# A change to a kernel

A Trainium2 kernel in Tile for eight cores. Each change is traced through the code before it is run; then its result is given, and at the end why.

## The inputs

From the reference program:

~~~python
D_MODEL = 2048
BATCH = 1
SEQ = 256
DEPTH = 1
N_MEM = 256
D_MIX = D_MODEL
D_CONV = 3 * D_MIX // 8
D_POOL = 3 * D_MIX // 8
D_XATT = D_MIX // 4
CONV_HEAD_DIM = 128
CONV_HEADS = D_CONV // CONV_HEAD_DIM
CONV_WIDTH = 3
POOL_WINDOWS = (2, 4, 8, 16)
POOL_GROUPS = len(POOL_WINDOWS)
POOL_GROUP_DIM = D_POOL // POOL_GROUPS
XATT_HEADS = 4
XATT_HEAD_DIM = D_XATT // XATT_HEADS
D_FF = ((8 * D_MODEL // 3 + 255) // 256) * 256
FFN_CONV_WIDTH = 3
D_IN = 3 * D_CONV + D_POOL + D_XATT
EPS = 1e-6
kernel_name = "hybrid_conv_pool_memxattn_block"
_drawn_inputs = setup_float32
def setup_float32(seed: int = 0) -> dict:
    key = jax.random.key(0)
    ks = jax.random.split(key, 18)
    f32 = jnp.float32
    nrm = lambda k, shape, scale: (jax.random.normal(k, shape, f32) * scale)
    gain = lambda k, shape: 1.0 + 0.05 * jax.random.normal(k, shape, f32)
    L = DEPTH
    return {
        "x": jax.random.normal(ks[0], (BATCH, SEQ, D_MODEL), f32),
        "mem": jax.random.normal(ks[1], (BATCH, N_MEM, D_MODEL), f32),
        "g_mix": gain(ks[2], (L, D_MODEL)),
        "g_mem": gain(ks[3], (L, D_MODEL)),
        "w_in": nrm(ks[4], (L, D_MODEL, D_IN), D_MODEL ** -0.5),
        "conv_w": nrm(ks[5], (L, CONV_WIDTH, D_CONV), CONV_WIDTH ** -0.5),
        "pool_w": nrm(ks[6], (L, POOL_GROUPS, POOL_GROUP_DIM, POOL_GROUP_DIM), POOL_GROUP_DIM ** -0.5),
        "pool_scale": gain(ks[7], (L, D_POOL)),
        "w_kv": nrm(ks[8], (L, D_MODEL, 2 * D_XATT), D_MODEL ** -0.5),
        "w_out": nrm(ks[9], (L, D_MIX, D_MODEL), D_MIX ** -0.5),
        "g_ffn": gain(ks[10], (L, D_MODEL)),
        "w_up": nrm(ks[11], (L, D_MODEL, 2 * D_FF), D_MODEL ** -0.5),
        "ffn_conv_w": nrm(ks[12], (L, FFN_CONV_WIDTH, 2 * D_FF), FFN_CONV_WIDTH ** -0.5),
        "ffn_conv_b": nrm(ks[13], (L, 2 * D_FF), 0.01),
        "w_down": nrm(ks[14], (L, D_FF, D_MODEL), D_FF ** -0.5),
        "g_final": gain(ks[15], (D_MODEL,)),
    }
def setup_float32(seed=0):
    import zlib
    import numpy as np
    out = dict(_drawn_inputs(seed))
    spreads = {}
    factors = {'g_mem': 8.0, 'ffn_conv_b': 22.53, 'pool_scale': 7.343, 'g_ffn': 4.476}
    for name, (base, spread) in spreads.items():
        noise = np.random.default_rng([zlib.crc32(name.encode()), seed]).standard_normal(out[name].shape)
        drawn = base * np.exp(spread * noise) if base else spread * noise
        out[name] = __import__('jax').numpy.asarray(drawn.astype(out[name].dtype))
    for name, factor in factors.items():
        out[name] = (out[name] * factor).astype(out[name].dtype)
    return out
def setup_inputs():
    return {k: jnp.asarray(v).astype(jnp.bfloat16) for k, v in setup_float32(0).items()}
~~~

## The kernel

This version passes the check below.

~~~python
import math
import numpy as np
import concourse.bass as bass
from concourse import mybir
from concourse.libnrt import PhysicalAddress, logical_to_physical_core_id, get_dma_mask_from_physical
from concourse.kernels.custom_comms.operand import DstId, remote_transfer
BF = mybir.dt.bfloat16
F32 = mybir.dt.float32
ACTF = mybir.ActivationFunctionType
ALU = mybir.AluOpType
AX = mybir.AxisListType
EPS = 1e-6
S, D, NF = 256, 2048, 704
SCALE = 1.0 / math.sqrt(128.0)
WINDOWS = (2, 4, 8, 16)
def input_shard_spec():
    q = ("core_b", "hbm")
    c8 = ("core_b", "hbm", "core_a")
    r8 = ("core_a", "core_b", "hbm")
    return {
        "x": (None, None, q),
        "mem": (None, None, q),
        "w_in": (None, q, None),
        "w_kv": (None, q, None),
        "w_out": (None, None, c8),
        "w_down": (None, None, c8),
        "g_ffn": (None, c8),
        "g_final": (c8,),
        "g_mix": (None, q),
        "g_mem": (None, q),
        "conv_w": (None, None, r8),
        "pool_scale": (None, r8),
        "pool_w": (None, ("core_a", "core_b"), None, "hbm"),
    }
def _pool_consts():
    p = np.zeros((4, 256, 256), np.float32)
    for g, k in enumerate(WINDOWS):
        for t in range(256):
            lo = max(0, t - k + 1)
            p[g, lo:t + 1, t] = 1.0 / (t + 1 - lo)
            p[g, t, t] -= 1.0
    return np.concatenate([p[:, :128, :], p[:, 128:, 128:]], axis=2)
def _np_bf16(a):
    import ml_dtypes
    return a.astype(ml_dtypes.bfloat16)
def kernel(tc, ins, outs):
    nc = tc.nc
    out = outs[0]
    ident_d = nc.inline_tensor(_np_bf16(np.eye(128, dtype=np.float32)))
    pool_d = nc.inline_tensor(_np_bf16(_pool_consts()))
    SEMS = 18
    pid = nc.sync.partition_id()
    qa = pid // 4
    with tc.sbuf_pool(name="sb", bufs=1) as sb, tc.psum_pool(name="ps", bufs=8) as pp:
        def t(shape, dt=BF, name=None):
            return sb.tile(shape, dt, name=name)
        def ps(shape, dt=F32):
            return pp.tile(shape, dt, tag="ps", name="ps")
        sa_cm = tc.sbuf_pool(name="sa", bufs=1)
        sa = sa_cm.__enter__()
        def ta(shape, dt=BF, name=None):
            return sa.tile(shape, dt, name=name)
        rKV = t([128, 4, 516], name="rKV")
        rQ = t([128, 4, 134], name="rQ")
        rCV = t([128, 4, 576], name="rCV")
        rPV = t([128, 4, 384], name="rPV")
        eATT = t([128, 8, 128], name="eATT")
        eCV = t([96, 8, 256], name="eCV")
        ePL = t([96, 8, 256], name="ePL")
        eX = [t([128, 8, 256], name=f"eX{c}") for c in range(2)]
        eSQ = t([8, 256], F32, name="eSQ")
        eA = [t([128 if i < 5 else 64, 8, 256], name=f"eA{i}") for i in range(6)]
        eO = [t([128, 8, 258], name=f"eO{i}") for i in range(2)]
        sKV = t([128, 2, 516], name="sKV")
        sQ = t([128, 4, 134], name="sQ")
        sCV = t([128, 4, 576], name="sCV")
        sPV = t([128, 2, 384], name="sPV")
        shared = [rKV, rQ, rCV, rPV, eATT, eCV, ePL, *eX, eSQ, *eA, *eO]
        SP = nc.sync
        gates = {}
        def gate(name, *dmas):
            gates.setdefault(name, []).extend(dmas)
        def release(name, inst):
            for d in gates.pop(name):
                tc.add_manual_dep(d.ins, inst.ins.name, mybir.DependencyInfo(
                    mybir.DependencyClass.Sync, mybir.DependencyReason.DATA), reason="gate")
        ident = t([128, 128], name="ident")
        nc.scalar.dma_start(out=ident[:], in_=ident_d[:, :])
        memt = ta([128, 2, 512], name="memt")
        SP.dma_start(out=memt[:], in_=ins["mem"][0].rearrange("(t p) d -> p t d", p=128))
        xt = ta([128, 2, 512], name="xt")
        nc.scalar.dma_start(out=xt[:], in_=ins["x"][0].rearrange("(t p) d -> p t d", p=128))
        wkv = ta([128, 4, 512], name="wkv")
        kvd = ins["w_kv"][0].rearrange("(k p) f -> p k f", p=128)
        SP.dma_start(out=wkv[:, :, 0:256], in_=kvd[:, :, bass.ds(qa * 256, 256)])
        SP.dma_start(out=wkv[:, :, 256:512], in_=kvd[:, :, bass.ds(qa * 256 + 512, 256)])
        wind = ins["w_in"][0].rearrange("(k p) f -> p k f", p=128)
        wq = ta([128, 4, 256], name="wq")
        SP.dma_start(out=wq[:], in_=wind[:, :, bass.ds(qa * 256 + 3072, 256)])
        wcv = ta([128, 3, 4, 384], name="wcv")
        for i, off in enumerate((768, 1536, 0)):
            SP.dma_start(out=wcv[:, i], in_=wind[:, :, bass.ds(qa * 384 + off, 384)])
        wpv = ta([128, 4, 384], name="wpv")
        SP.dma_start(out=wpv[:], in_=wind[:, :, bass.ds(qa * 384 + 2304, 384)])
        vA = t([14, 128], name="vA")
        nc.vector.memset(vA[:], 0.0)
        r4 = lambda ap: ap[0].rearrange("(k p) -> k p", p=128)
        PQ = nc.gpsimd
        PQ.dma_start(out=vA[0:4, :], in_=r4(ins["g_mem"]))
        PQ.dma_start(out=vA[4:8, :], in_=r4(ins["g_mix"]))
        PQ.dma_start(out=vA[8:10, :], in_=r4(ins["g_ffn"]))
        PQ.dma_start(out=vA[10:13, 0:96], in_=ins["conv_w"][0])
        PQ.dma_start(out=vA[13:14, 0:96], in_=ins["pool_scale"][:, :])
        pcst = t([128, 384], name="pcst")
        pcd = pool_d[:, :, :].rearrange("g p f -> p g f")
        SP.dma_start(out=pcst[:].unsqueeze(1), in_=pcd[:, bass.ds(pid // 2, 1), :])
        pw = t([96, 2, 96], name="pw")
        SP.dma_start(out=pw[:], in_=ins["pool_w"][0, 0].rearrange("(k p) f -> p k f", p=96))
        xown = t([128, 2, 256], name="xown")
        SP.dma_start(out=xown[:], in_=ins["x"][0].rearrange("(t p) d -> p t d", p=128)[:, :, bass.ds(qa * 256, 256)])
        wo96 = t([96, 16, 256], name="wo96")
        wo128 = t([128, 4, 256], name="wo128")
        for lo in (0, 8):
            gate("wo", SP.dma_start(out=wo96[:, lo:lo + 8], in_=ins["w_out"][0, 96 * lo:96 * lo + 768].rearrange("(k p) f -> p k f", p=96)))
        gate("wo", SP.dma_start(out=wo128[:], in_=ins["w_out"][0, 1536:2048].rearrange("(k p) f -> p k f", p=128)))
        wup = [t([128, 8, 1408], name=f"wup{c}") for c in range(2)]
        upd = ins["w_up"][0].rearrange("(j a c p) f -> c p a j f", j=4, a=2, c=2, p=128)
        n = 0
        for lo, hi in ((0, 384), (384, 704)):
            for gv in range(2):
                for c in range(2):
                    for a in range(2):
                        d = SP.dma_start(out=wup[c][:, 4 * a:4 * a + 4, gv * 704 + lo:gv * 704 + hi],
                                         in_=upd[c, :, a, :, bass.ds(pid * 704 + gv * 5632 + lo, hi - lo)])
                        gate(f"up{n}", d)
                        n += 1
        vBall = t([48, 128], name="vBall")
        nc.vector.memset(vBall[:], 0.0)
        fcw = ins["ffn_conv_w"][0]
        fcb = ins["ffn_conv_b"][:, :]
        for gv in range(2):
            off = pid * 704 + gv * 5632
            for src, row, w in ((fcw, gv * 18, 3), (fcb, 36 + gv * 6, 1)):
                for k in range(w):
                    SP.dma_start(out=vBall[row + 6 * k:row + 6 * k + 5, :], in_=src[k, bass.ds(off, 640)].rearrange("(k p) -> k p", p=128))
                    SP.dma_start(out=vBall[row + 6 * k + 5:row + 6 * k + 6, 64 * gv:64 * gv + 64], in_=src[k:k + 1, bass.ds(off + 640, 64)])
        gfin = t([128, 256], name="gfin")
        SP.dma_start(out=gfin[:], in_=ins["g_final"][:].unsqueeze(0).broadcast_to([128, 256]))
        wdm = t([128, 8, 5, 256], name="wdm")
        wdt = t([64, 8, 256], name="wdt")
        wdd = ins["w_down"][0].rearrange("(r k) f -> k r f", r=8)
        for i in range(5):
            gate("down", SP.dma_start(out=wdm[:, :, i, :], in_=wdd[128 * i:128 * i + 128]))
        gate("down", SP.dma_start(out=wdt[:], in_=wdd[640:704]))
        wz = t([128, 512], name="wz")
        nc.vector.memset(wz[:], 0.0)
        pwarm = ps([128, 512])
        def warm(k):
            for _ in range(k):
                nc.tensor.matmul(pwarm[:], wz[:, 0:128], wz[:], start=True, stop=True)
        warm(8)
        nc.scalar.preload_act_table_set("natural_log_exp_and_others")
        epsc = t([128, 1], F32, name="epsc")
        nc.vector.memset(epsc[:], EPS)
        ones_b = t([128, 1], name="ones_b")
        nc.vector.memset(ones_b[:], 1.0)
        ones8 = t([8, 128], F32, name="ones8")
        nc.vector.memset(ones8[:], 1.0)
        with tc.collective(replica_groups=[list(range(8))], shared_outs=[b[:] for b in shared], sems=SEMS) as cc:
            sem = iter(cc.sems)
            def quad(dst, src_of):
                s = next(sem)
                for arm in tc.SwitchCoreId([mybir.EngineType.Pool], n=256):
                    lg, node = arm.logical % 128, arm.node_id_4
                    me_r = lg % 8
                    a, j = me_r // 4, me_r % 4
                    me = logical_to_physical_core_id(lg, node, trn_type="TRN2")
                    tr = []
                    for dj in range(4):
                        other = logical_to_physical_core_id(lg - me_r + 4 * a + dj, node, trn_type="TRN2")
                        full = get_dma_mask_from_physical(me, other)
                        mask = 0xF << (4 * dj)
                        assert full & mask == mask, (lg, node, dj, hex(full))
                        pa = PhysicalAddress.from_phys(other)
                        tr.append(remote_transfer(dst_ids=[DstId(rid=pa.rid, pnc=pa.pnc)], dma_engine_mask=mask,
                                                  remote_sem=s.sem, src=src_of(dj), dst=dst[:, j, :]))
                    cc.remote_dma_fused(tr)
                cc.wait_inc(s, 16, acquire=[dst[:]])
            def allg(dst, src, pat="R p f -> S p R f"):
                s = next(sem)
                inc = cc.remote_dma_broadcast_einops(dst, src, remote_sem=s, repeat=pat)
                cc.wait_inc(s, inc, acquire=[dst])
            pv_ = ps([128, 14], BF)
            nc.tensor.transpose(pv_[:], vA[:], ident[0:14, 0:14])
            vecA = t([128, 14], F32, name="vecA")
            nc.vector.tensor_copy(vecA[:], pv_[:])
            sq_junk = t([128, 512], name="sqj")
            def prep(src, gcol, name):
                ss = t([128, 2], F32, name=name + "ss")
                pT = ps([128, 4, 256], BF)
                for tt in range(2):
                    for k in range(4):
                        nc.tensor.transpose(pT[:, k, tt * 128:tt * 128 + 128], src[:, tt, k * 128:k * 128 + 128], ident[:])
                xT = ta([128, 4, 256], name=name + "T")
                for k in range(4):
                    g = vecA[:, gcol + k:gcol + k + 1]
                    if k % 2:
                        nc.scalar.activation(xT[:, k, :], pT[:, k, :], ACTF.Copy, scale=g)
                    else:
                        nc.vector.tensor_scalar_mul(xT[:, k, :], pT[:, k, :], g)
                for tt in range(2):
                    nc.scalar.activation(sq_junk[:], src[:, tt, :], ACTF.Square, accum_out=ss[:, tt:tt + 1])
                return xT, ss
            def hilo(dst, n, src):
                nc.vector.tensor_copy(dst[:, 0:n], src)
                nc.vector.tensor_tensor(dst[:, n:2 * n], src, dst[:, 0:n], ALU.subtract)
            def proj(xT, w, n, tt):
                p = ps([128, n])
                for k in range(4):
                    nc.tensor.matmul(p[:], xT[:, k, tt * 128:tt * 128 + 128], w[:, k, :], start=k == 0, stop=k == 3)
                return p
            memT, ssm = prep(memt, 0, "mem")
            for tt in range(2):
                p = proj(memT, wkv, 512, tt)
                for h in range(2):
                    o = sKV[:, h, 0:512].rearrange("p (kv t c) -> p kv t c", kv=2, t=2)[:, :, tt, :]
                    i = p[:].rearrange("p (kv h c) -> p kv h c", kv=2, h=2)[:, :, h, :]
                    if h:
                        nc.scalar.copy(o, i)
                    else:
                        nc.vector.tensor_copy(o, i)
            for h in range(2):
                hilo(sKV[:, h, 512:516], 2, ssm[:])
            quad(rKV, lambda dj: sKV[:, dj // 2, :])
            xT, ssx = prep(xt, 4, "x")
            for tt in range(2):
                p = proj(xT, wq, 256, tt)
                for h in range(2):
                    dj = 2 * h + tt
                    if h:
                        nc.scalar.copy(sQ[:, dj, 0:128], p[:, 128 * h:128 * h + 128])
                    else:
                        nc.vector.tensor_copy(sQ[:, dj, 0:128], p[:, 128 * h:128 * h + 128])
                    hilo(sQ[:, dj, 128:132], 2, ssx[:])
                    hilo(sQ[:, dj, 132:134], 1, ssx[:, tt:tt + 1])
            quad(rQ, lambda dj: sQ[:, dj, :])
            for i in range(3):
                for tt in range(2):
                    p = proj(xT, wcv[:, i], 384, tt)
                    o = sCV[:, :, tt * 288 + i * 96:tt * 288 + i * 96 + 96]
                    iv = p[:].rearrange("p (j c) -> p j c", j=4)
                    if tt:
                        nc.scalar.copy(o, iv)
                    else:
                        nc.vector.tensor_copy(o, iv)
            quad(rCV, lambda dj: sCV[:, dj, :])
            for tt in range(2):
                p = proj(xT, wpv, 384, tt)
                o = sPV[:, :, tt * 192:tt * 192 + 192]
                iv = p[:].rearrange("p (h c) -> p h c", h=2)
                if tt:
                    e = nc.scalar.copy(o, iv)
                else:
                    nc.vector.tensor_copy(o, iv)
            release("wo", e)
            release("up0", e)
            quad(rPV, lambda dj: sPV[:, dj // 2, :])
            def rstd_of(aps, name):
                n = sum(ap.shape[2] // 2 for ap in aps)
                r = t([128, n], F32, name=name)
                o = 0
                for ap in aps:
                    m = ap.shape[2] // 2
                    nc.vector.tensor_reduce(r[:, o:o + m], ap.rearrange("p s (h n) -> p n s h", h=2), AX.XY, ALU.add)
                    o += m
                nc.scalar.activation(r[:], r[:], ACTF.Ln, bias=epsc[:], scale=1.0 / D)
                nc.scalar.activation(r[:], r[:], ACTF.Exp, scale=-0.5)
                return r
            rm = rstd_of([rKV[:, :, 512:516]], "rm")
            dm = t([128, 2, 128], name="dm")
            for tt in range(2):
                nc.vector.tensor_scalar_mul(dm[:, tt, :], ident[:], rm[:, tt:tt + 1])
            pk = ps([128, 256])
            for tt in range(2):
                for s in range(4):
                    nc.tensor.matmul(pk[:, tt * 128:tt * 128 + 128], rKV[:, s, tt * 128:tt * 128 + 128], dm[:, tt, :], start=s == 0, stop=s == 3)
            kT = t([128, 256], name="kT")
            nc.scalar.copy(kT[:], pk[:])
            rx = rstd_of([rQ[:, :, 128:132], rQ[:, :, 132:134]], "rx")
            pq = ps([128, 128])
            for s in range(4):
                nc.tensor.matmul(pq[:], rQ[:, s, 0:128], ident[:], start=s == 0, stop=s == 3)
            qT = t([128, 128], name="qT")
            nc.vector.tensor_copy(qT[:], pq[:])
            psc = ps([128, 256])
            nc.tensor.matmul(psc[:], qT[:], kT[:], start=True, stop=True)
            st = t([128, 4], F32, name="st")
            nc.vector.tensor_scalar_mul(st[:, 0:1], rx[:, 2:3], SCALE)
            nc.vector.reduce_max(st[:, 1:2], psc[:], AX.X)
            nc.vector.tensor_scalar(st[:, 1:2], st[:, 1:2], st[:, 0:1], -1.0, ALU.mult, ALU.mult)
            pe = t([128, 256], name="pe")
            nc.scalar.activation(pe[:], psc[:], ACTF.Exp, bias=st[:, 1:2], scale=st[:, 0:1], accum_out=st[:, 2:3])
            nc.vector.reciprocal(st[:, 3:4], st[:, 2:3])
            pn = t([128, 256], name="pn")
            nc.vector.tensor_scalar_mul(pn[:], pe[:], st[:, 3:4])
            pt = ps([128, 2, 128], BF)
            pT = t([128, 2, 128], name="pT")
            for tt in range(2):
                nc.tensor.transpose(pt[:, tt, :], pn[:, tt * 128:tt * 128 + 128], ident[:])
                nc.vector.tensor_scalar_mul(pT[:, tt, :], pt[:, tt, :], rm[:, tt:tt + 1])
            po = ps([128, 128])
            for tt in range(2):
                for s in range(4):
                    nc.tensor.matmul(po[:], rKV[:, s, 256 + tt * 128:256 + tt * 128 + 128], pT[:, tt, :], start=tt + s == 0, stop=tt + s == 4)
            att = t([128, 128], name="att")
            nc.scalar.copy(att[:], po[:])
            allg(eATT[:], att[:])
            dx = t([128, 2, 128], name="dx")
            for tt in range(2):
                nc.vector.tensor_scalar_mul(dx[:, tt, :], ident[:], rx[:, tt:tt + 1])
            pc = []
            for i in range(3):
                p = ps([96, 256])
                for tt in range(2):
                    for s in range(4):
                        nc.tensor.matmul(p[:, tt * 128:tt * 128 + 128], rCV[:, s, tt * 288 + i * 96:tt * 288 + i * 96 + 96], dx[:, tt, :], start=s == 0, stop=s == 3)
                pc.append(p)
            cx = t([96, 256], F32, name="cx")
            nc.scalar.copy(cx[:], pc[1][:])
            u = t([96, 256], F32, name="u")
            nc.vector.tensor_mul(u[:], cx[:], pc[0][:])
            cv = t([96, 256], F32, name="cv")
            nc.scalar.activation(cv[:], u[:], ACTF.Copy, scale=vecA[0:96, 12:13])
            for w in (1, 2):
                nc.vector.scalar_tensor_tensor(cv[:, w:], u[:, :256 - w], vecA[0:96, 12 - w:13 - w], cv[:, w:], ALU.mult, ALU.add)
            cvo = t([96, 256], name="cvo")
            nc.vector.tensor_mul(cvo[:], cv[:], pc[2][:])
            allg(eCV[:], cvo[:])
            pcs = t([128, 384], name="pcs")
            nc.vector.tensor_scalar_mul(pcs[:, 0:256], pcst[:, 0:256], rx[:, 0:1])
            nc.vector.tensor_scalar_mul(pcs[:, 256:384], pcst[:, 256:384], rx[:, 1:2])
            ppo = ps([96, 2, 256])
            for c in range(2):
                for s in range(4):
                    nc.tensor.matmul(ppo[:, c, :], rPV[:, s, c * 96:c * 96 + 96], pcs[:, 0:256], start=s == 0, stop=False)
                for s in range(4):
                    nc.tensor.matmul(ppo[:, c, 128:256], rPV[:, s, 192 + c * 96:192 + c * 96 + 96], pcs[:, 256:384], start=False, stop=s == 3)
            pld = t([96, 2, 256], name="pld")
            nc.vector.tensor_copy(pld[:, 0, :], ppo[:, 0, :])
            nc.scalar.copy(pld[:, 1, :], ppo[:, 1, :])
            pp2 = ps([96, 256])
            for c in range(2):
                nc.tensor.matmul(pp2[:], pw[:, c, :], pld[:, c, :], start=c == 0, stop=c == 1)
            plo = t([96, 256], name="plo")
            e = nc.vector.tensor_scalar_mul(plo[:], pp2[:], vecA[0:96, 13:14])
            for i in (1, 2, 3):
                release(f"up{i}", e)
            allg(ePL[:], plo[:])
            x1r = t([128, 2, 256], name="x1r")
            x1g = t([128, 2, 256], name="x1g")
            x1q = t([128, 2, 256], name="x1q")
            pss = ps([1, 256])
            for c in range(2):
                cs = slice(c * 128, c * 128 + 128)
                p = ps([128, 256])
                for h in range(4):
                    nc.tensor.matmul(p[:], wo128[:, h, cs], eATT[:, 2 * h:2 * h + 2, :].rearrange("p a t -> p (a t)"), start=h == 0, stop=False)
                for tt in range(2):
                    nc.tensor.matmul(p[:, tt * 128:tt * 128 + 128], xown[:, tt, cs], ident[:], start=False, stop=False)
                for r in range(8):
                    nc.tensor.matmul(p[:], wo96[:, r, cs], eCV[:, r, :], start=False, stop=False)
                for r in range(8):
                    nc.tensor.matmul(p[:], wo96[:, 8 + r, cs], ePL[:, r, :], start=False, stop=r == 7)
                e = nc.vector.tensor_scalar_mul(x1g[:, c, :], p[:], vecA[:, 8 + c:9 + c])
                nc.scalar.activation(x1q[:, c, :], p[:], ACTF.Square)
                allg(eX[c][:], x1g[:, c, :])
                nc.tensor.matmul(pss[:], ones_b[:], x1q[:, c, :], start=c == 0, stop=c == 1)
                nc.scalar.copy(x1r[:, c, :], p[:])
            for i in range(4, 16):
                release(f"up{i}", e)
            release("down", e)
            ssr = t([1, 256], F32, name="ssr")
            nc.vector.tensor_copy(ssr[:], pss[:])
            allg(eSQ[:], ssr[:], "R p f -> S (R p) f")
            prs = ps([128, 256])
            nc.tensor.matmul(prs[:], ones8[:], eSQ[:], start=True, stop=True)
            rsb = t([128, 256], F32, name="rsb")
            nc.scalar.activation(rsb[:], prs[:], ACTF.Ln, bias=epsc[:], scale=1.0 / D)
            e = nc.scalar.activation(rsb[:], rsb[:], ACTF.Exp, scale=-0.5)
            with tc.issue_after(e.ins):
                nc.scalar.preload_act_table_set("silu_and_others")
            sa_cm.__exit__(None, None, None)
            sl_cm = tc.sbuf_pool(name="sl", bufs=1, reuse_waits="tile")
            sl = sl_cm.__enter__()
            pB = ps([128, 48], BF)
            nc.tensor.transpose(pB[:], vBall[:], ident[0:48, 0:48])
            vecB = t([128, 48], F32, name="vecB")
            nc.vector.tensor_copy(vecB[:], pB[:])
            vm = t([128, 4], F32, name="vm")
            nc.vector.tensor_add(vm[:, 0:3], vecB[:, 5:18:6], vecB[:, 23:36:6])
            nc.vector.tensor_add(vm[:, 3:4], vecB[:, 41:42], vecB[:, 47:48])
            def vb(gv, w, i):
                if i == 5:
                    return vm[:, w:w + 1]
                c = gv * 18 + w * 6 + i if w < 3 else 36 + gv * 6 + i
                return vecB[:, c:c + 1]
            wmx = [t([128, 8, 128], name=f"wmx{c}") for c in range(2)]
            for c in range(2):
                for gv in range(2):
                    nc.vector.tensor_copy(wmx[c][:, :, gv * 64:gv * 64 + 64], wup[c][:, :, gv * 704 + 640:gv * 704 + 704])
            def up_tile(gv, i):
                p = ps([128, 256])
                for c in range(2):
                    for r in range(8):
                        if i < 5:
                            l = wup[c][:, r, gv * 704 + i * 128:gv * 704 + i * 128 + 128]
                        else:
                            l = wmx[c][:, r, :]
                        nc.tensor.matmul(p[:], l, eX[c][:, r, :], start=c + r == 0, stop=c + r == 8)
                uu = sl.tile([128, 256], F32, name="uu", bufs=3)
                nc.vector.tensor_mul(uu[:], p[:], rsb[:])
                v = sl.tile([128, 256], F32, name="uv", bufs=6)
                nc.scalar.activation(v[:], uu[:], ACTF.Identity, bias=vb(gv, 3, i), scale=vb(gv, 2, i))
                for w in (1, 2):
                    nc.vector.scalar_tensor_tensor(v[:, w:], uu[:, :256 - w], vb(gv, 2 - w, i), v[:, w:], ALU.mult, ALU.add)
                return v
            def finish(i, g, v):
                n = 128 if i < 5 else 64
                sg = sl.tile([128, 256], F32, name="sg", bufs=2)
                e = nc.scalar.activation(sg[0:n, :], g[0:n, :], ACTF.Silu)
                if i == 5:
                    v = sl.tile([64, 256], F32, name="vmix")
                    nc.vector.tensor_copy(v[:], g[64:128, :])
                a = t([n, 256], name=f"a{i}")
                nc.vector.tensor_mul(a[:], sg[0:n, :], v[:])
                allg(eA[i][:], a[:])
                return e
            for tiles in ((0, 1, 2), (5, 3, 4)):
                g = {i: up_tile(0, i) for i in tiles}
                for i in tiles:
                    e = finish(i, g[i], up_tile(1, i) if i < 5 else None)
            with tc.issue_after(e.ins):
                nc.scalar.preload_act_table_set("natural_log_exp_and_others")
            for tt in range(2):
                ts = slice(tt * 128, tt * 128 + 128)
                p = ps([128, 256])
                for c in range(2):
                    nc.tensor.matmul(p[:, c * 128:c * 128 + 128], x1r[:, c, ts], ident[:], start=c == 0, stop=False)
                for i in (0, 1, 2, 5, 3, 4):
                    for r in range(8):
                        w = wdm[:, r, i, :] if i < 5 else wdt[:, r, :]
                        nc.tensor.matmul(p[:], eA[i][:, r, ts], w, start=False, stop=i == 4 and r == 7)
                pay = t([128, 258], name=f"pay{tt}")
                sso = t([128, 1], F32, name=f"sso{tt}")
                nc.scalar.activation(sq_junk[:, 0:256], p[:], ACTF.Square, accum_out=sso[:])
                hilo(pay[:, 256:258], 1, sso[:])
                nc.vector.tensor_mul(pay[:, 0:256], p[:], gfin[:])
                allg(eO[tt][:], pay[:])
                rf = t([128, 1], F32, name=f"rf{tt}")
                nc.vector.tensor_reduce(rf[:], eO[tt][:, :, 256:258], AX.XY, ALU.add)
                nc.scalar.activation(rf[:], rf[:], ACTF.Ln, bias=epsc[:], scale=1.0 / D)
                nc.scalar.activation(rf[:], rf[:], ACTF.Exp, scale=-0.5)
                o = sl.tile([128, 2048], BF, name=f"o{tt}")
                ov = o[:].rearrange("p (j a c) -> p a j c", j=4, a=2)
                for a in range(2):
                    nc.vector.tensor_scalar_mul(ov[:, a], eO[tt][:, 4 * a:4 * a + 4, 0:256], rf[:])
                nc.sync.dma_start(out=out[0, ts, :], in_=o[:])
            sl_cm.__exit__(None, None, None)
~~~

## The check

Each version is built for the chip and then run in the instruction-level simulator with its race detector on. The run must end, and the outputs must be finite and agree with the reference within bounds. A version can fail by a data race, a semaphore race, a deadlock, NaN or inf, wrong values, a read of memory that it has not written, or a refusal by the build. The simulator fills memory that was never written with NaN and refuses most reads of bytes that still belong to an earlier tile. Tile gives a tile its slot at its first write; tiles of one tag take their slots in the order in which the code first writes them, while other ready work may be reordered; a deadlock over slots is found when the kernel is built.

## Change 1, to the kernel above

~~~diff
--- before.py
+++ after.py
@@ -51,7 +51,7 @@
     SEMS = 18
     pid = nc.sync.partition_id()
     qa = pid // 4
-    with tc.sbuf_pool(name="sb", bufs=1) as sb, tc.psum_pool(name="ps", bufs=8) as pp:
+    with tc.sbuf_pool(name="sb", bufs=1) as sb, tc.psum_pool(name="ps", bufs=7) as pp:
         def t(shape, dt=BF, name=None):
             return sb.tile(shape, dt, name=name)
         def ps(shape, dt=F32):
@@ -88,12 +88,20 @@
         nc.scalar.dma_start(out=ident[:], in_=ident_d[:, :])
         memt = ta([128, 2, 512], name="memt")
         SP.dma_start(out=memt[:], in_=ins["mem"][0].rearrange("(t p) d -> p t d", p=128))
-        xt = ta([128, 2, 512], name="xt")
-        nc.scalar.dma_start(out=xt[:], in_=ins["x"][0].rearrange("(t p) d -> p t d", p=128))
+        vG = t([8, 128], name="vG")
+        vA = t([6, 128], name="vA")
+        vB = t([6, 2, 4, 128], name="vB")
+        nc.vector.memset(vB[:], 0.0)
+        nc.vector.memset(vA[:], 0.0)
+        r4 = lambda ap: ap[0].rearrange("(k p) -> k p", p=128)
+        nc.scalar.dma_start(out=vG[0:4, :], in_=r4(ins["g_mem"]))
+        nc.scalar.dma_start(out=vG[4:8, :], in_=r4(ins["g_mix"]))
         wkv = ta([128, 4, 512], name="wkv")
         kvd = ins["w_kv"][0].rearrange("(k p) f -> p k f", p=128)
         SP.dma_start(out=wkv[:, :, 0:256], in_=kvd[:, :, bass.ds(qa * 256, 256)])
         SP.dma_start(out=wkv[:, :, 256:512], in_=kvd[:, :, bass.ds(qa * 256 + 512, 256)])
+        xt = ta([128, 2, 512], name="xt")
+        SP.dma_start(out=xt[:], in_=ins["x"][0].rearrange("(t p) d -> p t d", p=128))
         wind = ins["w_in"][0].rearrange("(k p) f -> p k f", p=128)
         wq = ta([128, 4, 256], name="wq")
         SP.dma_start(out=wq[:], in_=wind[:, :, bass.ds(qa * 256 + 3072, 256)])
@@ -102,15 +110,10 @@
             SP.dma_start(out=wcv[:, i], in_=wind[:, :, bass.ds(qa * 384 + off, 384)])
         wpv = ta([128, 4, 384], name="wpv")
         SP.dma_start(out=wpv[:], in_=wind[:, :, bass.ds(qa * 384 + 2304, 384)])
-        vA = t([14, 128], name="vA")
-        nc.vector.memset(vA[:], 0.0)
-        r4 = lambda ap: ap[0].rearrange("(k p) -> k p", p=128)
         PQ = nc.gpsimd
-        PQ.dma_start(out=vA[0:4, :], in_=r4(ins["g_mem"]))
-        PQ.dma_start(out=vA[4:8, :], in_=r4(ins["g_mix"]))
-        PQ.dma_start(out=vA[8:10, :], in_=r4(ins["g_ffn"]))
-        PQ.dma_start(out=vA[10:13, 0:96], in_=ins["conv_w"][0])
-        PQ.dma_start(out=vA[13:14, 0:96], in_=ins["pool_scale"][:, :])
+        PQ.dma_start(out=vA[0:2, :], in_=r4(ins["g_ffn"]))
+        PQ.dma_start(out=vA[2:5, 0:96], in_=ins["conv_w"][0])
+        PQ.dma_start(out=vA[5:6, 0:96], in_=ins["pool_scale"][:, :])
         pcst = t([128, 384], name="pcst")
         pcd = pool_d[:, :, :].rearrange("g p f -> p g f")
         SP.dma_start(out=pcst[:].unsqueeze(1), in_=pcd[:, bass.ds(pid // 2, 1), :])
@@ -118,43 +121,43 @@
         SP.dma_start(out=pw[:], in_=ins["pool_w"][0, 0].rearrange("(k p) f -> p k f", p=96))
         xown = t([128, 2, 256], name="xown")
         SP.dma_start(out=xown[:], in_=ins["x"][0].rearrange("(t p) d -> p t d", p=128)[:, :, bass.ds(qa * 256, 256)])
-        wo96 = t([96, 16, 256], name="wo96")
-        wo128 = t([128, 4, 256], name="wo128")
-        for lo in (0, 8):
-            gate("wo", SP.dma_start(out=wo96[:, lo:lo + 8], in_=ins["w_out"][0, 96 * lo:96 * lo + 768].rearrange("(k p) f -> p k f", p=96)))
-        gate("wo", SP.dma_start(out=wo128[:], in_=ins["w_out"][0, 1536:2048].rearrange("(k p) f -> p k f", p=128)))
-        wup = [t([128, 8, 1408], name=f"wup{c}") for c in range(2)]
-        upd = ins["w_up"][0].rearrange("(j a c p) f -> c p a j f", j=4, a=2, c=2, p=128)
-        n = 0
-        for lo, hi in ((0, 384), (384, 704)):
-            for gv in range(2):
-                for c in range(2):
-                    for a in range(2):
-                        d = SP.dma_start(out=wup[c][:, 4 * a:4 * a + 4, gv * 704 + lo:gv * 704 + hi],
-                                         in_=upd[c, :, a, :, bass.ds(pid * 704 + gv * 5632 + lo, hi - lo)])
-                        gate(f"up{n}", d)
-                        n += 1
-        vBall = t([48, 128], name="vBall")
-        nc.vector.memset(vBall[:], 0.0)
         fcw = ins["ffn_conv_w"][0]
         fcb = ins["ffn_conv_b"][:, :]
         for gv in range(2):
             off = pid * 704 + gv * 5632
-            for src, row, w in ((fcw, gv * 18, 3), (fcb, 36 + gv * 6, 1)):
-                for k in range(w):
-                    SP.dma_start(out=vBall[row + 6 * k:row + 6 * k + 5, :], in_=src[k, bass.ds(off, 640)].rearrange("(k p) -> k p", p=128))
-                    SP.dma_start(out=vBall[row + 6 * k + 5:row + 6 * k + 6, 64 * gv:64 * gv + 64], in_=src[k:k + 1, bass.ds(off + 640, 64)])
+            SP.dma_start(out=vB[0:5, gv, 0:3, :], in_=fcw[:, bass.ds(off, 640)].rearrange("k (i p) -> i k p", p=128))
+            SP.dma_start(out=vB[5:6, 0, 0:3, 64 * gv:64 * gv + 64], in_=fcw[:, bass.ds(off + 640, 64)].unsqueeze(0))
+            SP.dma_start(out=vB[0:5, gv, 3, :], in_=fcb[0, bass.ds(off, 640)].rearrange("(i p) -> i p", p=128))
+            SP.dma_start(out=vB[5:6, 0, 3, 64 * gv:64 * gv + 64], in_=fcb[:, bass.ds(off + 640, 64)])
         gfin = t([128, 256], name="gfin")
         SP.dma_start(out=gfin[:], in_=ins["g_final"][:].unsqueeze(0).broadcast_to([128, 256]))
+        wo96 = t([96, 16, 256], name="wo96")
+        wo128 = t([128, 4, 256], name="wo128")
+        wup = [t([128, 8, 1408], name=f"wup{c}") for c in range(2)]
+        upd = ins["w_up"][0].rearrange("(j a c p) f -> c p a j f", j=4, a=2, c=2, p=128)
+        ups = [(lo, hi, gv, c, a) for lo, hi in ((0, 384), (384, 704)) for gv in range(2) for c in range(2) for a in range(2)]
+        def load_up(n):
+            lo, hi, gv, c, a = ups[n]
+            d = SP.dma_start(out=wup[c][:, 4 * a:4 * a + 4, gv * 704 + lo:gv * 704 + hi],
+                             in_=upd[c, :, a, :, bass.ds(pid * 704 + gv * 5632 + lo, hi - lo)])
+            gate(f"up{n}", d)
+        load_up(0)
+        gate("wo", SP.dma_start(out=wo128[:], in_=ins["w_out"][0, 1536:2048].rearrange("(k p) f -> p k f", p=128)))
+        for lo in (0, 8):
+            gate("wo", SP.dma_start(out=wo96[:, lo:lo + 8], in_=ins["w_out"][0, 96 * lo:96 * lo + 768].rearrange("(k p) f -> p k f", p=96)))
+        for n in range(1, 16):
+            load_up(n)
         wdm = t([128, 8, 5, 256], name="wdm")
         wdt = t([64, 8, 256], name="wdt")
         wdd = ins["w_down"][0].rearrange("(r k) f -> k r f", r=8)
-        for i in range(5):
-            gate("down", SP.dma_start(out=wdm[:, :, i, :], in_=wdd[128 * i:128 * i + 128]))
-        gate("down", SP.dma_start(out=wdt[:], in_=wdd[640:704]))
+        for i in (0, 1, 2, 5, 3, 4):
+            if i < 5:
+                gate("down", SP.dma_start(out=wdm[:, :, i, :], in_=wdd[128 * i:128 * i + 128]))
+            else:
+                gate("down", SP.dma_start(out=wdt[:], in_=wdd[640:704]))
         wz = t([128, 512], name="wz")
         nc.vector.memset(wz[:], 0.0)
-        pwarm = ps([128, 512])
+        pwarm = pp.tile([128, 512], F32, tag="warm", name="warm", bufs=1)
         def warm(k):
             for _ in range(k):
                 nc.tensor.matmul(pwarm[:], wz[:, 0:128], wz[:], start=True, stop=True)
@@ -166,7 +169,9 @@
         nc.vector.memset(ones_b[:], 1.0)
         ones8 = t([8, 128], F32, name="ones8")
         nc.vector.memset(ones8[:], 1.0)
-        with tc.collective(replica_groups=[list(range(8))], shared_outs=[b[:] for b in shared], sems=SEMS) as cc:
+        ET = mybir.EngineType
+        with tc.manual_schedule(engines={ET.PE, ET.DVE, ET.Activation, ET.Pool, ET.SP}), \
+                tc.collective(replica_groups=[list(range(8))], shared_outs=[b[:] for b in shared], sems=SEMS) as cc:
             sem = iter(cc.sems)
             def quad(dst, src_of):
                 s = next(sem)
@@ -190,27 +195,27 @@
                 s = next(sem)
                 inc = cc.remote_dma_broadcast_einops(dst, src, remote_sem=s, repeat=pat)
                 cc.wait_inc(s, inc, acquire=[dst])
-            pv_ = ps([128, 14], BF)
-            nc.tensor.transpose(pv_[:], vA[:], ident[0:14, 0:14])
-            vecA = t([128, 14], F32, name="vecA")
-            nc.vector.tensor_copy(vecA[:], pv_[:])
             sq_junk = t([128, 512], name="sqj")
-            def prep(src, gcol, name):
-                ss = t([128, 2], F32, name=name + "ss")
+            def prep_t(src):
                 pT = ps([128, 4, 256], BF)
                 for tt in range(2):
                     for k in range(4):
                         nc.tensor.transpose(pT[:, k, tt * 128:tt * 128 + 128], src[:, tt, k * 128:k * 128 + 128], ident[:])
+                return pT
+            def prep_e(pT, gcol, name):
                 xT = ta([128, 4, 256], name=name + "T")
                 for k in range(4):
-                    g = vecA[:, gcol + k:gcol + k + 1]
+                    g = vecG[:, gcol + k:gcol + k + 1]
                     if k % 2:
                         nc.scalar.activation(xT[:, k, :], pT[:, k, :], ACTF.Copy, scale=g)
                     else:
                         nc.vector.tensor_scalar_mul(xT[:, k, :], pT[:, k, :], g)
+                return xT
+            def prep_s(src, name):
+                ss = t([128, 2], F32, name=name + "ss")
                 for tt in range(2):
                     nc.scalar.activation(sq_junk[:], src[:, tt, :], ACTF.Square, accum_out=ss[:, tt:tt + 1])
-                return xT, ss
+                return ss
             def hilo(dst, n, src):
                 nc.vector.tensor_copy(dst[:, 0:n], src)
                 nc.vector.tensor_tensor(dst[:, n:2 * n], src, dst[:, 0:n], ALU.subtract)
@@ -219,30 +224,43 @@
                 for k in range(4):
                     nc.tensor.matmul(p[:], xT[:, k, tt * 128:tt * 128 + 128], w[:, k, :], start=k == 0, stop=k == 3)
                 return p
-            memT, ssm = prep(memt, 0, "mem")
-            for tt in range(2):
-                p = proj(memT, wkv, 512, tt)
+            pmT = prep_t(memt)
+            pvg = ps([128, 8], BF)
+            nc.tensor.transpose(pvg[:], vG[:], ident[0:8, 0:8])
+            vecG = t([128, 8], F32, name="vecG")
+            nc.vector.tensor_copy(vecG[:], pvg[:])
+            memT = prep_e(pmT, 0, "mem")
+            ssm = prep_s(memt, "mem")
+            ev = []
+            pk2 = [proj(memT, wkv, 512, tt) for tt in range(2)]
+            pxT = prep_t(xt)
+            for tt in range(2):
                 for h in range(2):
                     o = sKV[:, h, 0:512].rearrange("p (kv t c) -> p kv t c", kv=2, t=2)[:, :, tt, :]
-                    i = p[:].rearrange("p (kv h c) -> p kv h c", kv=2, h=2)[:, :, h, :]
+                    i = pk2[tt][:].rearrange("p (kv h c) -> p kv h c", kv=2, h=2)[:, :, h, :]
                     if h:
                         nc.scalar.copy(o, i)
                     else:
                         nc.vector.tensor_copy(o, i)
-            for h in range(2):
-                hilo(sKV[:, h, 512:516], 2, ssm[:])
+                if tt == 0:
+                    xT = prep_e(pxT, 4, "x")
+                    for h in range(2):
+                        hilo(sKV[:, h, 512:516], 2, ssm[:])
             quad(rKV, lambda dj: sKV[:, dj // 2, :])
-            xT, ssx = prep(xt, 4, "x")
+            ssx = prep_s(xt, "x")
+            pA = ps([128, 6], BF)
+            nc.tensor.transpose(pA[:], vA[:], ident[0:6, 0:6])
+            vecA = t([128, 6], F32, name="vecA")
+            nc.vector.tensor_copy(vecA[:], pA[:])
             for tt in range(2):
                 p = proj(xT, wq, 256, tt)
-                for h in range(2):
-                    dj = 2 * h + tt
-                    if h:
-                        nc.scalar.copy(sQ[:, dj, 0:128], p[:, 128 * h:128 * h + 128])
-                    else:
-                        nc.vector.tensor_copy(sQ[:, dj, 0:128], p[:, 128 * h:128 * h + 128])
-                    hilo(sQ[:, dj, 128:132], 2, ssx[:])
-                    hilo(sQ[:, dj, 132:134], 1, ssx[:, tt:tt + 1])
+                o = sQ[:].rearrange("p (h t) c -> p h t c", h=2)[:, :, tt, 0:128]
+                iv = p[:].rearrange("p (h c) -> p h c", h=2)
+                nc.vector.tensor_copy(o, iv)
+            for dj in range(4):
+                hilo(sQ[:, dj, 128:132], 2, ssx[:])
+                e = nc.vector.tensor_copy(sQ[:, dj, 132:134], sQ[:, dj, 128 + dj % 2:132:2])
+            release("up0", e)
             quad(rQ, lambda dj: sQ[:, dj, :])
             for i in range(3):
                 for tt in range(2):
@@ -263,20 +281,14 @@
                 else:
                     nc.vector.tensor_copy(o, iv)
             release("wo", e)
-            release("up0", e)
             quad(rPV, lambda dj: sPV[:, dj // 2, :])
-            def rstd_of(aps, name):
-                n = sum(ap.shape[2] // 2 for ap in aps)
+            def rstd_of(ap, n, name):
                 r = t([128, n], F32, name=name)
-                o = 0
-                for ap in aps:
-                    m = ap.shape[2] // 2
-                    nc.vector.tensor_reduce(r[:, o:o + m], ap.rearrange("p s (h n) -> p n s h", h=2), AX.XY, ALU.add)
-                    o += m
+                nc.vector.tensor_reduce(r[:], ap.rearrange("p s (h n) -> p n s h", h=2), AX.XY, ALU.add)
                 nc.scalar.activation(r[:], r[:], ACTF.Ln, bias=epsc[:], scale=1.0 / D)
                 nc.scalar.activation(r[:], r[:], ACTF.Exp, scale=-0.5)
                 return r
-            rm = rstd_of([rKV[:, :, 512:516]], "rm")
+            rm = rstd_of(rKV[:, :, 512:516], 2, "rm")
             dm = t([128, 2, 128], name="dm")
             for tt in range(2):
                 nc.vector.tensor_scalar_mul(dm[:, tt, :], ident[:], rm[:, tt:tt + 1])
@@ -286,7 +298,8 @@
                     nc.tensor.matmul(pk[:, tt * 128:tt * 128 + 128], rKV[:, s, tt * 128:tt * 128 + 128], dm[:, tt, :], start=s == 0, stop=s == 3)
             kT = t([128, 256], name="kT")
             nc.scalar.copy(kT[:], pk[:])
-            rx = rstd_of([rQ[:, :, 128:132], rQ[:, :, 132:134]], "rx")
+            rx = rstd_of(rQ[:, :, 128:132], 2, "rx")
+            rxo = rstd_of(rQ[:, :, 132:134], 1, "rxo")
             pq = ps([128, 128])
             for s in range(4):
                 nc.tensor.matmul(pq[:], rQ[:, s, 0:128], ident[:], start=s == 0, stop=s == 3)
@@ -295,7 +308,7 @@
             psc = ps([128, 256])
             nc.tensor.matmul(psc[:], qT[:], kT[:], start=True, stop=True)
             st = t([128, 4], F32, name="st")
-            nc.vector.tensor_scalar_mul(st[:, 0:1], rx[:, 2:3], SCALE)
+            nc.vector.tensor_scalar_mul(st[:, 0:1], rxo[:], SCALE)
             nc.vector.reduce_max(st[:, 1:2], psc[:], AX.X)
             nc.vector.tensor_scalar(st[:, 1:2], st[:, 1:2], st[:, 0:1], -1.0, ALU.mult, ALU.mult)
             pe = t([128, 256], name="pe")
@@ -330,9 +343,9 @@
             u = t([96, 256], F32, name="u")
             nc.vector.tensor_mul(u[:], cx[:], pc[0][:])
             cv = t([96, 256], F32, name="cv")
-            nc.scalar.activation(cv[:], u[:], ACTF.Copy, scale=vecA[0:96, 12:13])
+            nc.scalar.activation(cv[:], u[:], ACTF.Copy, scale=vecA[0:96, 4:5])
             for w in (1, 2):
-                nc.vector.scalar_tensor_tensor(cv[:, w:], u[:, :256 - w], vecA[0:96, 12 - w:13 - w], cv[:, w:], ALU.mult, ALU.add)
+                nc.vector.scalar_tensor_tensor(cv[:, w:], u[:, :256 - w], vecA[0:96, 4 - w:5 - w], cv[:, w:], ALU.mult, ALU.add)
             cvo = t([96, 256], name="cvo")
             nc.vector.tensor_mul(cvo[:], cv[:], pc[2][:])
             allg(eCV[:], cvo[:])
@@ -352,7 +365,7 @@
             for c in range(2):
                 nc.tensor.matmul(pp2[:], pw[:, c, :], pld[:, c, :], start=c == 0, stop=c == 1)
             plo = t([96, 256], name="plo")
-            e = nc.vector.tensor_scalar_mul(plo[:], pp2[:], vecA[0:96, 13:14])
+            e = nc.vector.tensor_scalar_mul(plo[:], pp2[:], vecA[0:96, 5:6])
             for i in (1, 2, 3):
                 release(f"up{i}", e)
             allg(ePL[:], plo[:])
@@ -371,7 +384,7 @@
                     nc.tensor.matmul(p[:], wo96[:, r, cs], eCV[:, r, :], start=False, stop=False)
                 for r in range(8):
                     nc.tensor.matmul(p[:], wo96[:, 8 + r, cs], ePL[:, r, :], start=False, stop=r == 7)
-                e = nc.vector.tensor_scalar_mul(x1g[:, c, :], p[:], vecA[:, 8 + c:9 + c])
+                e = nc.vector.tensor_scalar_mul(x1g[:, c, :], p[:], vecA[:, c:c + 1])
                 nc.scalar.activation(x1q[:, c, :], p[:], ACTF.Square)
                 allg(eX[c][:], x1g[:, c, :])
                 nc.tensor.matmul(pss[:], ones_b[:], x1q[:, c, :], start=c == 0, stop=c == 1)
@@ -387,36 +400,31 @@
             rsb = t([128, 256], F32, name="rsb")
             nc.scalar.activation(rsb[:], prs[:], ACTF.Ln, bias=epsc[:], scale=1.0 / D)
             e = nc.scalar.activation(rsb[:], rsb[:], ACTF.Exp, scale=-0.5)
-            with tc.issue_after(e.ins):
-                nc.scalar.preload_act_table_set("silu_and_others")
+            nc.scalar.preload_act_table_set("silu_and_others")
             sa_cm.__exit__(None, None, None)
             sl_cm = tc.sbuf_pool(name="sl", bufs=1, reuse_waits="tile")
             sl = sl_cm.__enter__()
-            pB = ps([128, 48], BF)
-            nc.tensor.transpose(pB[:], vBall[:], ident[0:48, 0:48])
-            vecB = t([128, 48], F32, name="vecB")
+            pB = ps([128, 2, 4, 6], BF)
+            for gv in range(2):
+                for w in range(4):
+                    nc.tensor.transpose(pB[:, gv, w, :], vB[:, gv, w, :], ident[0:6, 0:6])
+            vecB = t([128, 2, 4, 6], F32, name="vecB")
             nc.vector.tensor_copy(vecB[:], pB[:])
-            vm = t([128, 4], F32, name="vm")
-            nc.vector.tensor_add(vm[:, 0:3], vecB[:, 5:18:6], vecB[:, 23:36:6])
-            nc.vector.tensor_add(vm[:, 3:4], vecB[:, 41:42], vecB[:, 47:48])
             def vb(gv, w, i):
-                if i == 5:
-                    return vm[:, w:w + 1]
-                c = gv * 18 + w * 6 + i if w < 3 else 36 + gv * 6 + i
-                return vecB[:, c:c + 1]
+                return vecB[:, gv, w, i:i + 1]
             wmx = [t([128, 8, 128], name=f"wmx{c}") for c in range(2)]
             for c in range(2):
                 for gv in range(2):
                     nc.vector.tensor_copy(wmx[c][:, :, gv * 64:gv * 64 + 64], wup[c][:, :, gv * 704 + 640:gv * 704 + 704])
-            def up_tile(gv, i):
-                p = ps([128, 256])
-                for c in range(2):
-                    for r in range(8):
-                        if i < 5:
-                            l = wup[c][:, r, gv * 704 + i * 128:gv * 704 + i * 128 + 128]
-                        else:
-                            l = wmx[c][:, r, :]
-                        nc.tensor.matmul(p[:], l, eX[c][:, r, :], start=c + r == 0, stop=c + r == 8)
+            def up_mm(p, gv, i, c):
+                for r in range(8):
+                    l = wup[c][:, r, gv * 704 + i * 128:gv * 704 + i * 128 + 128] if i < 5 else wmx[c][:, r, :]
+                    nc.tensor.matmul(p[:], l, eX[c][:, r, :], start=c + r == 0, stop=c + r == 8)
+            def up_tile(gv, i, p=None):
+                if p is None:
+                    p = ps([128, 256])
+                    for c in range(2):
+                        up_mm(p, gv, i, c)
                 uu = sl.tile([128, 256], F32, name="uu", bufs=3)
                 nc.vector.tensor_mul(uu[:], p[:], rsb[:])
                 v = sl.tile([128, 256], F32, name="uv", bufs=6)
@@ -436,11 +444,14 @@
                 allg(eA[i][:], a[:])
                 return e
             for tiles in ((0, 1, 2), (5, 3, 4)):
-                g = {i: up_tile(0, i) for i in tiles}
+                pg = {i: ps([128, 256]) for i in tiles}
+                for c in range(2):
+                    for i in tiles:
+                        up_mm(pg[i], 0, i, c)
+                g = {i: up_tile(0, i, pg[i]) for i in tiles}
                 for i in tiles:
                     e = finish(i, g[i], up_tile(1, i) if i < 5 else None)
-            with tc.issue_after(e.ins):
-                nc.scalar.preload_act_table_set("natural_log_exp_and_others")
+            nc.scalar.preload_act_table_set("natural_log_exp_and_others")
             for tt in range(2):
                 ts = slice(tt * 128, tt * 128 + 128)
                 p = ps([128, 256])
~~~

### Trace

1. The diff in order.
 - `psum_pool(... bufs=7)`, and `pwarm` moves to tag "warm" with `bufs=1`.
 - `vA` [14,128] becomes `vG` [8,128] (g_mem, g_mix, ACT queue) plus `vA` [6,128] (Pool queue). `vBall` [48,128] becomes `vB` [6,2,4,128].
 - `xt` loads on SP after `wkv`; `wo`, `up`, `down` and `gfin` loads are reordered on SP.
 - `tc.manual_schedule` over five engines wraps the collective; both `issue_after` blocks go.
 - `prep` splits into `prep_t`, `prep_e`, `prep_s`. The q copy becomes one DVE copy, and `sQ[132:134]` is copied from `sQ[128:132]`.
 - "up0" is released after the sQ block; `rxo` splits off `rx`; `vecA` indices move.
 - `pB`/`vecB` become four-dimensional and `vm` goes. `up_mm` runs c outermost over three tiles.

2. PSUM space. The widest "ps" tiles are `pT` [128,4,256] bf16, `proj` n=512 fp32 and `ppo` [96,2,256] fp32, each 2048 bytes, one bank each. Seven plus one "warm" bank is eight, which the Trainium skill's PSUM page gives as the bank count. It fits exactly.

3. Slots with seven banks, engines in written order. First writes run pmT 1, pvg 2, pk2[0] 3, pk2[1] 4, pxT 5, pA 6, q tt=0 7, q tt=1 8. Does the eighth wait on something later? pmT's last readers are in `prep_e(pmT...)`, written before `pk2`, so a slot returns. Middle: three `pc` tiles, then `ppo` and `pp2`, at most five live. The x1 loop holds `pss` and one or two `p`. The up loop holds three `pg` and one or two value tiles. Every slot wait is on a reader written earlier, so no cycle arises.

4. In-order engine cycles. PE: pmT, pvg, k/v matmuls (needing memT), pxT, pA, q matmuls (needing xT). DVE: vecG after pvg, even `prep_e` parts, pk2[0] copy, xT parts after pxT, hilo after ssm, pk2[1] copy, vecA after pA. ACT: odd memT parts, both memory Squares, pk2[0] copy, odd xT parts, pk2[1] copy, ssx. Each wait points to something written earlier. In the final tt loop, DVE and ACT stall at `rf` for eO[0], but pay0's producers precede it on every core, so the sends go out.

5. SP gates. New SP order ends: vB, gfin, up0, wo128, wo96 twice, up1 to up15, down. Does any releasing instruction need an SP load behind its own gate? "up0" waits for the last sQ copy, which needs xt and wq. "wo" waits for the sPV eviction, which needs wpv. up1 to up3 wait for `plo`, which needs pcst and pw, all ahead of up0. up4 onward and down wait for the last `x1r` copy, which needs wo and xown, both ahead. `wmx` needs up8 to up15 and sits on DVE after the x1 work. No cycle. How `manual_schedule` treats gated loads traced before its block is not printed.

6. vecG and vecA. `vG` rows 0:4 and 4:8 are both loaded, so all 8 are written; `gcol` 0 and 4 match. In `vA`, g_ffn is 0:2, conv_w 2:5, pool_scale 5. Old conv index 12 was conv_w row 2, now 4; w=1 reads 3 and w=2 reads 2, old 11 and 10. `vecA[:, c:c + 1]` is g_ffn. Columns 96:128 of rows 2 to 5 come from the memset.

7. vB by hand. gv=0: `[0:5,0,0:3,:]` takes [5,3,128], row i, tap k. Row 5 takes [1,3,64] into columns 0:64. gv=1 writes `[0:5,1,...]` and row 5 of gv slot 0, columns 64:128. The memset covers unused row 5 of slot 1. Hence `vb(0,w,5)` gives gate parameters on partitions 0:64 and value ones on 64:128, as `vm` did; w=3 is the bias. `up_tile(1,5)` is never called.

8. pB transposes write 6 bf16 elements at byte offsets 12·(4gv+w): 0, 12, ..., 84. Each run is even and starts on a 4-byte boundary. The PSUM page warns that 2-byte transposes write pairs as words and clear bank bits; every pair here is an aligned word and nothing accumulates, so the values stand. vecG and pA have 8 and 6 elements, also even.

9. sQ. hilo puts hi0, hi1, lo0, lo1 in 128..131. For dj=0 the slice 128:132:2 gives 128, 130 = hi0, lo0; for dj=3, 129:132:2 gives 129, 131 = hi1, lo1. That matches the old 132:134. It is a DVE read after a DVE write, which the VectorE page says is not safe by queue order alone; Tile tracks it as an access dependency. The q copy with index tt covers dj = tt and 2+tt, as before. `rxo` reduces two columns into one, replacing `rx[:, 2:3]`.

10. Up matmuls. Each `pg` has its own bank; start only at c=0, r=0, stop only at c=1, r=7. Interleaving three groups across banks does not let one start flag clear another's bits. uv holds three g plus a value tile, under six.

11. Space: vB adds 2048 bytes a partition where vBall had 256, so the sum is close. With 32-byte rounding: shared and send buffers 74,496. Constants and weights 86,400 (wup 45,056, wdm 20,480, wo96 8,192, vB 2,048 among them). Remaining sb tiles 25,024. Total sb 185,920. The sa pool is 2048·5 + 4096 + 9216 + 3072 = 26,624, giving 212,544. The SBUF page's 224 − 16 gives about 208 KiB, about 212,800, leaving under 300 bytes. The sl pool is 20,480, smaller than sa. It fits on the printed lines, though any unprinted reservation above that margin would refuse it.

12. Activation tables. The silu preload follows the Exp in ACT written order and the ln/exp preload follows the last Silu, so program order replaces `issue_after`.

13. Weighing. No wrong index, unwritten read or wait cycle was found. The residual risks are the margin of under 300 bytes and the treatment of gated loads beside the written-order block. The riskiest new access is the read of `vecB[:, 0, w, 5]`, closed by the two row-5 loads at `64 * gv`. The forecast is that the version passes.

Verdict before the run: it passes the check (chance of passing: 75 in 100).

### Result

The version passed the check.

## Why change 1 passed

A near version read memory that it had not written, or went out of bounds:

~~~text
concourse.bass_interp.WorkerFailure: Worker process crashed during simulation: 1 (exit code 1), 2 (exit code 1), 3 (exit code 1), 4 (exit code 1), 5 (exit code 1), 6 (exit code 1), 7 (exit code 1), 8 (exit code 1)
Worker 1 raised ValueError: vB_135: access pattern [[640, 3], [1, 640]] at element offset 0, with 2-byte elements, spans bytes [0, 1280) of each partition, counted from the tensor's first byte there, but the tensor's bytes there are [0, 256). On trn2 a run past the end does not wrap into the next partition: it lands on whatever is allocated after the tensor in the same one. Keep the access inside the tensor, or allocate one tensor that covers the whole range
[cut]
~~~

From that version to this one:

~~~diff
--- before.py
+++ after.py
@@ -91,5 +91,6 @@
         vG = t([8, 128], name="vG")
         vA = t([6, 128], name="vA")
-        vB = t([44, 128], name="vB")
+        vB = t([6, 2, 4, 128], name="vB")
+        nc.vector.memset(vB[:], 0.0)
         nc.vector.memset(vA[:], 0.0)
         r4 = lambda ap: ap[0].rearrange("(k p) -> k p", p=128)
@@ -125,7 +126,8 @@
         for gv in range(2):
             off = pid * 704 + gv * 5632
-            for src, row, n, tail in ((fcw, gv * 20, 3, 40), (fcb, gv * 20 + 15, 1, 43)):
-                SP.dma_start(out=vB[row:row + 5 * n, :].rearrange("(k i) p -> k i p", k=n), in_=src[:, bass.ds(off, 640)].rearrange("k (i p) -> k i p", p=128))
-                SP.dma_start(out=vB[tail:tail + n, 64 * gv:64 * gv + 64], in_=src[:, bass.ds(off + 640, 64)])
+            SP.dma_start(out=vB[0:5, gv, 0:3, :], in_=fcw[:, bass.ds(off, 640)].rearrange("k (i p) -> i k p", p=128))
+            SP.dma_start(out=vB[5:6, 0, 0:3, 64 * gv:64 * gv + 64], in_=fcw[:, bass.ds(off + 640, 64)].unsqueeze(0))
+            SP.dma_start(out=vB[0:5, gv, 3, :], in_=fcb[0, bass.ds(off, 640)].rearrange("(i p) -> i p", p=128))
+            SP.dma_start(out=vB[5:6, 0, 3, 64 * gv:64 * gv + 64], in_=fcb[:, bass.ds(off + 640, 64)])
         gfin = t([128, 256], name="gfin")
         SP.dma_start(out=gfin[:], in_=ins["g_final"][:].unsqueeze(0).broadcast_to([128, 256]))
@@ -403,11 +405,12 @@
             sl_cm = tc.sbuf_pool(name="sl", bufs=1, reuse_waits="tile")
             sl = sl_cm.__enter__()
-            pB = ps([128, 44], BF)
-            nc.tensor.transpose(pB[:], vB[:], ident[0:44, 0:44])
-            vecB = t([128, 44], F32, name="vecB")
+            pB = ps([128, 2, 4, 6], BF)
+            for gv in range(2):
+                for w in range(4):
+                    nc.tensor.transpose(pB[:, gv, w, :], vB[:, gv, w, :], ident[0:6, 0:6])
+            vecB = t([128, 2, 4, 6], F32, name="vecB")
             nc.vector.tensor_copy(vecB[:], pB[:])
             def vb(gv, w, i):
-                c = 40 + w if i == 5 else gv * 20 + w * 5 + i
-                return vecB[:, c:c + 1]
+                return vecB[:, gv, w, i:i + 1]
             wmx = [t([128, 8, 128], name=f"wmx{c}") for c in range(2)]
             for c in range(2):
~~~

The easiest place to break was the load of the FFN conv parameters. The near version wrote taps and tiles through `vB[row:row + 5 * n, :].rearrange("(k i) p -> k i p", k=n)`. That view puts k on the leading dim with a step of five rows, and makes i, a step of whole rows, a later dim. The message shows the result: pattern `[[640, 3], [1, 640]]` spans bytes [0, 1280) of each partition, while the [44, 128] tile has [0, 256) there. The message says that a run past the end does not wrap into the next partition. The Trainium skill's DMA page says the same, and adds why i cannot step rows there: an SBUF-side pattern takes its partition from dim 0 only.

In this version only i is on partitions. `vB = t([6, 2, 4, 128], name="vB")` puts gv, tap and p inside the row, and `vB[0:5, gv, 0:3, :]` is met by a DRAM source rearranged `"k (i p) -> i k p"`, so the reordering is done on the DRAM side. The row is 2·4·128·2 = 2048 bytes, and the largest access stays inside it.

The layout also needs eight transposes. Each reads `vB[:, gv, w, :]`, [6, 128], and writes six bf16 values at byte 12·(4gv+w), whole aligned words. Row 5 of gv slot 1 is transposed too, though no DMA writes it; `nc.vector.memset(vB[:], 0.0)` covers it.

The trace in hindsight. The forecast was right. Step 7 came nearest: it matched the new loads to `vb` and closed the unwritten row with the memset. It did not test the access pattern against the partition rule, which is what the near version broke; step 8 did test the new transposes' word alignment.

One clause of step 5 is false: up4 onward and down do not wait for the last `x1r` copy. `nc.scalar.copy(x1r[:, c, :], p[:])` is not assigned to `e`, so `release(f"up{i}", e)` and `release("down", e)` gate on the last `x1g` multiply, `e = nc.vector.tensor_scalar_mul(x1g[:, c, :], p[:], vecA[:, c:c + 1])`. That multiply reads the same `p`, which needs wo and xown, both ahead on SP, so the step's conclusion of no cycle stands. Step 11's sums for the remaining tiles rest partly on rounding and reservations not printed, but the pass settles that the space fits. The pass also settles, for the simulator, step 5's doubt about gated loads traced before `manual_schedule`, and steps 3 and 4 on slots and written order. Nothing on the chip is settled (not run).

To carry over. When a DMA into SBUF is merged to cover several row blocks, check that every dim after the first steps inside one partition's row, with the reordering on the DRAM side, and that rows no DMA fills are still set before a whole-tile read.
